# A change to a kernel

A Trainium2 kernel in raw Bass. Each change is traced through the code before it is run; then its result is given, and at the end why.

## The inputs

From the reference program:

~~~python
D_MODEL = 1024
BATCH = 1
SEQ = 256
DEPTH = 1
D_MIX = D_MODEL
ATTN_WIDTH = D_MIX // 2
HGRN_WIDTH = D_MIX - ATTN_WIDTH
ATTN_HEAD_DIM = 64
N_Q_HEADS = ATTN_WIDTH // ATTN_HEAD_DIM
N_KV_HEADS = 2
KV_WIDTH = N_KV_HEADS * ATTN_HEAD_DIM
WINDOW = 128
ATTN_BLOCK = 128
HGRN_HEAD_DIM = 128
N_HGRN_HEADS = HGRN_WIDTH // HGRN_HEAD_DIM
HGRN_CHUNK = 64
N_EXPERTS = 32
TOP_K = 4
D_EXPERT = D_MODEL
SWIGLU_LIMIT = 7.0
SWIGLU_ALPHA = 1.702
LN_EPS = 1e-5
RMS_EPS = 1e-6
DEEPNORM_ALPHA = (2.0 * DEPTH) ** 0.25
DEEPNORM_BETA = (8.0 * DEPTH) ** -0.25
IN_WIDTHS = (ATTN_WIDTH, KV_WIDTH, KV_WIDTH, HGRN_WIDTH, HGRN_WIDTH, HGRN_WIDTH, HGRN_WIDTH, HGRN_WIDTH)
IN_COLS = sum(IN_WIDTHS)
IN_SPLITS = tuple(int(c) for c in np.cumsum(IN_WIDTHS)[:-1])
kernel_name = 'hymba_swa_hgrn2_moe_encoder'
_drawn_inputs = setup_inputs
def setup_inputs(seed: int = 0) -> dict:
    key = jax.random.key(seed)
    ks = jax.random.split(key, 20)
    f32 = jnp.float32
    nrm = lambda k, shape, sc: jax.random.normal(k, shape, f32) * sc
    col_scale = jnp.concatenate([
        jnp.full((w,), sc, f32) for w, sc in zip(
            IN_WIDTHS, (1.0, 1.0, DEEPNORM_BETA, 1.0, DEEPNORM_BETA, 1.0, 1.0, 1.0))])
    return {
        'x': nrm(ks[0], (BATCH, SEQ, D_MODEL), 1.0),
        'emb_ln_g': 1.0 + nrm(ks[1], (D_MODEL,), 0.02),
        'emb_ln_b': nrm(ks[2], (D_MODEL,), 0.02),
        'w_in': nrm(ks[3], (DEPTH, D_MODEL, IN_COLS), D_MODEL ** -0.5) * col_scale,
        'attn_sink': nrm(ks[4], (DEPTH, N_Q_HEADS), 0.5),
        'hgrn_lb_logits': nrm(ks[5], (2, DEPTH + 1, HGRN_WIDTH), 0.1),
        'hgrn_norm_g': 1.0 + nrm(ks[6], (DEPTH, HGRN_WIDTH), 0.02),
        'w_out': nrm(ks[7], (DEPTH, D_MIX, D_MODEL), D_MIX ** -0.5 * DEEPNORM_BETA),
        'ln1_g': 1.0 + nrm(ks[8], (DEPTH, D_MODEL), 0.02),
        'ln1_b': nrm(ks[9], (DEPTH, D_MODEL), 0.02),
        'w_router': nrm(ks[10], (DEPTH, D_MODEL, N_EXPERTS), D_MODEL ** -0.5),
        'b_router': nrm(ks[11], (DEPTH, N_EXPERTS), 0.01),
        'w_up': nrm(ks[12], (DEPTH, N_EXPERTS, D_MODEL, 2 * D_EXPERT), D_MODEL ** -0.5),
        'b_up': nrm(ks[13], (DEPTH, N_EXPERTS, 2 * D_EXPERT), 0.01),
        'w_down': nrm(ks[14], (DEPTH, N_EXPERTS, D_EXPERT, D_MODEL), D_EXPERT ** -0.5 * DEEPNORM_BETA),
        'b_down': nrm(ks[15], (DEPTH, N_EXPERTS, D_MODEL), 0.01),
        'ln2_g': 1.0 + nrm(ks[16], (DEPTH, D_MODEL), 0.02),
        'ln2_b': nrm(ks[17], (DEPTH, D_MODEL), 0.02),
    }
def setup_inputs(seed=0):
    import zlib
    import numpy as np
    out = dict(_drawn_inputs(seed))
    spreads = {}
    factors = {'attn_sink': 4.59,
     'hgrn_norm_g': 4.64,
     'b_router': 2.935,
     'b_up': 8.0,
     'b_down': 8.0,
     'ln2_g': 2.864,
     'ln2_b': 2.874}
    for name, (base, spread) in spreads.items():
        noise = np.random.default_rng([zlib.crc32(name.encode()), seed]).standard_normal(out[name].shape)
        drawn = base * np.exp(spread * noise) if base else spread * noise
        out[name] = __import__('jax').numpy.asarray(drawn.astype(out[name].dtype))
    for name, factor in factors.items():
        out[name] = (out[name] * factor).astype(out[name].dtype)
    return out
~~~

## The kernel

This version passes the check below. Parts that the changes do not touch are left out, as marked.

~~~python
from contextlib import ExitStack
import concourse.bass as bass
from concourse import mybir
F32 = mybir.dt.float32
F32R = mybir.dt.float32r
BF16 = mybir.dt.bfloat16
I32 = mybir.dt.int32
U32 = mybir.dt.uint32
ALU = mybir.AluOpType
ACT = mybir.ActivationFunctionType
AX_X = mybir.AxisListType.X
P = 128
TOPK = 4
WINDOW = 128
HG_CHUNK = 64
# ... lines 16 to 21 left out
def counted(eng, sem):
    state = {"n": 0}
    def tick(ins):
        state["n"] += 1
        ins.then_inc(sem, 1)
    def settle():
        eng.wait_ge(sem, state["n"])
    def link(ins):
        tick(ins)
        settle()
    return link, tick, settle, state
def encoder_layer(nc, x, emb_ln_g, emb_ln_b, w_in, attn_sink, hgrn_lb_logits, hgrn_norm_g, w_out,
                  ln1_g, ln1_b, w_router, b_router, w_up, b_up, w_down, b_down, ln2_g, ln2_b, out):
    D = x.shape[2]
    KT = D // P
    TT = x.shape[1] // P
    TOK = TT * P
    NE = w_router.shape[2]
    FF = w_down.shape[2]
    HQ = attn_sink.shape[1]
    DH, NG = 64, 2
    QPG = HQ // NG
    HW = hgrn_norm_g.shape[1]
    NH = HW // P
    NC = TOK // HG_CHUNK
# ... lines 47 to 50 left out
    CW = 4 * FF
# ... lines 52 to 58 left out
    SPLIT = range(1, 7)
    with ExitStack() as ctx:
        def sb(name, shape, dt=F32):
            return ctx.enter_context(nc.sbuf_tensor(name, shape, dt))
        def sem(name):
            return ctx.enter_context(nc.semaphore(name))
        bank = [ctx.enter_context(nc.psum_tensor(f"bank{i}", [P, 512], F32)) for i in range(8)]
        BUFS = 11
# ... lines 67 to 73 stand in the diff
                nc.sbuf_tensor("wbuf", [P, 2, CW], F32) as wbuf, \
                nc.sbuf_tensor("tail_mem", [P, 2 * CW], F32) as tail_mem, \
                nc.sbuf_tensor("late", [P, CW], F32) as late:
# ... lines 77 to 79 left out
        halves = ring[:, :, :].rearrange("p c (a n) -> p (c a) n", a=2)
        hT = late[:, 0:KT * TOK].rearrange("p (k n) -> p k n", k=KT)
# ... lines 82 to 90 stand in the diff
        state3 = halves[:, 3, 0:1024].rearrange("p (d n) -> p d n", d=2)
        scanm = wide(7)
# ... lines 93 to 95 left out
        actT = bench[:, 1024:1536]
        bias = actT
# ... lines 98 to 104 stand in the diff
        glu, lin, sig = (bench[:, o:o + 512] for o in (1536, 3072, 3584))
        act_ = sig
# ... lines 107 to 116 left out
        def w_raw(u):
            i = u % WBUF // 2
            return (wbuf[:, i - 1, :] if i else bench)[:, u % 2 * 2048:(u % 2 + 1) * 2048]
# ... lines 120 to 126 stand in the diff
        lncat = tail_mem[:, 4 * NH * TOK:]
# ... lines 128 to 136 stand in the diff
        qaT = mixa[:, 1024:2048].rearrange("p (j n) -> p j n", j=HQ // 2)
        FIXED = NE - 2
# ... lines 139 to 164 left out
        st = sb("st", [P, TT, 2, 6])
        mv = sb("mv", [P, TT, 2])
# ... lines 167 to 173 stand in the diff
        m8 = sb("m8", [P, TT, 8])
        i8 = sb("i8", [P, TT, 8], U32)
# ... lines 176 to 187 left out
        ln1b = (glu, dist[:, :, :].rearrange("p t n -> p (t n)"))
        bsel = sb("bsel", [P, SLOTS], BF16)
# ... lines 190 to 200 stand in the diff
        win_in = [sem(f"win_in{i}") for i in range(WBUF)]
        proj_read = [sem(f"proj_read{i}") for i in range(len(GROUPS))]
# ... lines 203 to 209 left out
        STEPS = [("hT", 0, 0), ("hT", 0, 1), ("first", 0, 0), ("hT", 1, 0), ("hT", 1, 1), ("first", 0, 1), ("first", 1, 0)]
        STEPS += [("first", 1, 1), ("proj", "qa", 1), ("proj", "kv", 0)] + two_of("zf0") + two("score", 0) + two("score", 1)
        STEPS += two_of("zf1") + two("pT", 0) + two("score", 2)
        STEPS += two_of("qh") + two("pT", 1) + two("score", 3)
        STEPS += [("proj", "ih", 0), ("pv", 0, 0), ("proj", "ih", 1)] + two("pT", 2) + two("kpT", 0)
# ... lines 215 to 222 stand in the diff
        def job_is_done(eng, j):
            eng.wait_ge(s["job_done"], J[j] + 1)
        def job_is_read(eng, j):
            eng.wait_ge(job_read[J[j] % 4], J[j] // 4 + 1)
        def job_bank(j):
            return bank[J[j] % 4]
        def read(ins, j):
            ins.then_inc(job_read[J[j] % 4], 1)
        rank_bank = (bank[1], bank[6])
# ... lines 232 to 240 stand in the diff
            return ap.rearrange("p (h c n) -> p c h n", h=2, c=2)[:, c]
        def pair(name, c):
# ... lines 243 to 246 left out
        w_out_v = w_out[0].rearrange("(k p) n -> p k n", p=P)
# ... lines 248 to 286 left out
        def load_chunk(sp, n):
            sp.dma_start(buffer(n), source(*what(n))).then_inc(chunk_in[n % BUFS], 16)
# ... lines 289 to 297 left out
        def _(sp):
            for t in range(TT):
                sp.dma_start(X[:, t, :], x_v[:, t, :]).then_inc(s[f"x_in{t}"], 16)
            for u, (name, h) in enumerate(UNITS):
                if u == WBUF:
                    for i in range(3):
                        sp.dma_start(braw[i * NE:(i + 1) * NE, :], b_up[0]).then_inc(s["braw_in"], 16)
                if u >= WBUF:
                    sp.wait_ge(s["proj_done"], u - WBUF + 1)
# ... lines 307 to 310 left out
                sp.dma_start(w_raw(u).rearrange("p (k n) -> p k n", k=KT),
                             w_in_v[:, :, c0:c0 + 256]).then_inc(win_in[u % WBUF], 16)
# ... lines 313 to 348 stand in the diff
            for c in range(2):
                sp.dma_start(bias[c * SLOTS:c * SLOTS + NE, :], b_down[0][:, c * 512:(c + 1) * 512]).then_inc(s["bias_in"], 16)
# ... lines 351 to 383 left out
        def _(pool):
# ... lines 385 to 413 left out
                   allow_small_or_imprecise_dtypes=True))
# ... lines 415 to 420 stand in the diff
        CONSTS, EPS_CONSTS, IDENT_CONSTS = 12, 2, 3
        @block.scalar
        def _(act):
            a = nc.scalar
            link, tick, settle, _ = counted(act, s["act_step"])
# ... lines 426 to 437 left out
            act.wait_ge(s["consts"], EPS_CONSTS)
# ... lines 439 to 453 left out
            def high(u):
                act.wait_ge(win_in[u % WBUF], 16 * (u // WBUF + 1))
                if u - 4 in SPLIT:
                    act.wait_ge(s["proj_done"], u - 4 + 1)
                a.copy(w_high(u), w_raw(u)).then_inc(s["w_high_ready"], 1)
            high(1)
            for i in range(2):
                for t in range(TT):
                    job_is_read(act, ("hT", t, i))
                a.copy(h_high[:, 4 * i:4 * i + 4, :], hT[:, 4 * i:4 * i + 4, :]).then_inc(s["h_high_ready"], 1)
# ... lines 464 to 470 left out
            for i, g in enumerate((ln1_g, ln1_b)):
                act.dma_start(ln1rows[i * KT:(i + 1) * KT, :], g[0].rearrange("(k p) -> k p", p=P)).then_inc(s["ln1rows_in"], 16)
            act.wait_ge(s["lbm_ready"], 1)
            a.activation(lbe[:, :, :, :], lbe[:, :, :, :], ACT.Exp).then_inc(s["lb_exp"], 1)
            def sig_gate(d):
                name = f"zf{d}"
                unit_is_done(act, name)
                tick(a.activation(tiles_of(hg[d]["k"], 0), pair(name, 0), ACT.Sigmoid))
# ... lines 479 to 492 stand in the diff
                    sc = score[b % 2][:, j * TOK:(j + 1) * TOK]
                    tick(a.activation(sc, sc, ACT.Exp, bias=nm[:, b % 2, j:j + 1], scale=DH ** -0.5,
                                      accum_out=den[:, b % 2, j:j + 1]))
                settle()
                a.activation(es[:, b % 2, :], es[:, b % 2, :], ACT.Exp).then_inc(s["prob_ready"], 1)
            def probs_turned(b):
                if b == 2:
                    job_is_done(act, ("pv", 0, 0))
# ... lines 501 to 510 stand in the diff
                    read(a.copy(kpt(d)[:, t, :], job_bank(("kpT", d, t))[:, :]), ("kpT", d, t))
            def sig_out(t):
                unit_is_done(act, "zg")
                a.activation(gz[:, t, :], proj_bank("zg", t)[:, :], ACT.Sigmoid).then_inc(s["zg_sig"], 1)
# ... lines 515 to 520 stand in the diff
            unit_is_done(act, "qa")
            q4 = qaT.rearrange("p j n -> p (j n)")
            tick(a.copy(tiles_of(q4, 0), pair("qa", 0)))
            a.copy(tiles_of(q4, 1), pair("qa", 1)).then_inc(proj_read[GI["qa"]], 1)
# ... lines 525 to 533 left out
            log_gate(1)
            exps(0)
# ... lines 536 to 553 stand in the diff
                for h in range(NH):
                    w = slice(h * P, (h + 1) * P)
                    ins = a.activation(scanm[:, t * HW + h * P:t * HW + (h + 1) * P], job_bank(("o", t, 0))[:, w], ACT.Square,
                                       accum_out=ssq[:, t, h:h + 1])
# ... lines 558 to 567 stand in the diff
            turned("x1T", 1, 0)
            turned("x1T", 1, 1)
# ... lines 570 to 575 left out
            def tokens_out(p, b=0):
                act.wait_ge(s["gath_done"], p + 1)
                a.copy(xg, bank[b][:, :]).then_inc(s["xg_ready"], 1)
# ... lines 579 to 582 left out
            def activated(p):
                for n in range(2):
                    act.wait_ge(s["glu_ready"], 2 * p + n + 1)
                    w = slice(n * 256, n * 256 + 256)
                    a.activation(sig[:, w], glu[:, w], ACT.Sigmoid, scale=SIG_ALPHA).then_inc(s["sig_ready"], 1)
            def summed(used, b=2):
                act.wait_ge(s["chunk_used"], used)
                a.copy(ysb, bank[b][:, :]).then_inc(s["y_ready"], 1)
            def act_turned(p):
                act.wait_ge(s["actT_ps"], p + 1)
                a.copy(actT, bank[3][:, :]).then_inc(s["actT_ready"], 1)
            def gates_turned(p, b=2):
                act.wait_ge(s["put_ps"], p + 2)
                a.copy(putT[:, :], bank[b][:, 0:TOK]).then_inc(s["put_ready"], 1)
# ... lines 597 to 609 left out
            act.wait_ge(s["bias_in"], 32)
            act.sem_inc(s["put_ready"], 1)
            act.sem_inc(s["y_ready"], 1)
# ... lines 613 to 630 left out
        def _(dve):
            v = nc.vector
            link, tick, settle, vstate = counted(dve, s["dve_step"])
# ... lines 634 to 642 left out
            def centred(t):
                dve.wait_ge(s["std_ready"], t + 1)
                link(v.reciprocal(rstd[:, t:t + 1], rstd[:, t:t + 1]))
                v.tensor_scalar(X[:, t, :], X[:, t, :], mv[:, t, 0:1], rstd[:, t:t + 1], ALU.subtract,
                                ALU.mult).then_inc(s["h_ready"], 1)
# ... lines 648 to 650 left out
                    ins = v.tensor_scalar(hT[:, 4 + k, t * P:(t + 1) * P], job_bank(("hT", t, 1))[:, k * P:(k + 1) * P],
                                          embT[:, 0, 4 + k:5 + k], embT[:, 1, 4 + k:5 + k], ALU.mult, ALU.add)
# ... lines 653 to 660 left out
            dve.wait_ge(s["lb_ps"], 1)
# ... lines 662 to 670 left out
            def low(u):
                dve.wait_ge(s["w_high_ready"], u - SPLIT[0] + 1)
                v.tensor_tensor(w_low(u), w_raw(u), w_high(u).bitcast(F32), ALU.subtract).then_inc(s["w_low_ready"], 1)
            low(1)
            for i in range(2):
# ... lines 676 to 679 left out
                v.tensor_tensor(h_low[:, k4, :], hT[:, k4, :], h_high[:, k4, :].bitcast(F32),
                                ALU.subtract).then_inc(s["h_low_ready"], 1)
# ... lines 682 to 686 left out
            v.tensor_tensor(lbe[:, :, :, :], lbt[:, :, :, :],
                            lbs[:, :, :].unsqueeze(2).broadcast_to([P, 2, 2, NH]), ALU.subtract).then_inc(s["lbm_ready"], 1)
            dve.wait_ge(s["consts"], CONSTS)
# ... lines 690 to 710 left out
            dve.sem_inc(proj_read[GI["kv"]], 1)
            low(5)
            low(6)
            def bias_rest(r, n):
                dve.wait_ge(s["bup_split"], 2 * n - 1)
                v.tensor_tensor(braw[r, :], braw[r, :], bsplit16[r, :], ALU.subtract).then_inc(s["bias_left"], 1)
            def cseq(ap):
                return ap.rearrange("p (c n) -> p c n", n=HG_CHUNK)
            def gates(d):
                dve.wait_ge(proj_read[GI[f"zf{d}"]], 1)
                B = hg[d]
                for h in range(NH):
                    w = slice(h * TOK, (h + 1) * TOK)
# ... lines 724 to 741 stand in the diff
                tick(v.tensor_copy(tiles_of(qhT, 1), pair("qh", 1)))
                settle()
# ... lines 744 to 758 stand in the diff
                    job_is_done(dve, ("pT", b - 2, 1))
                for h in range(2):
# ... lines 761 to 779 left out
            def shared(b):
                dve.wait_ge(s["prob_ready"], b + 1)
                link(v.tensor_tensor(den[:, b % 2, :], den[:, b % 2, :], es[:, b % 2, :], ALU.add))
                link(v.reciprocal(rden[:, b % 2, :], den[:, b % 2, :]))
                sc = score[b % 2].rearrange("p (j n) -> p j n", j=QPG)
# ... lines 785 to 790 stand in the diff
                                           (maskF, maskB)[d][:, 0:HG_CHUNK].bitcast(I32).unsqueeze(1).broadcast_to([P, NH, HG_CHUNK]),
                                           job_bank(("aT", d, t))[:, 0:NH * HG_CHUNK].rearrange("p (h n) -> p h n", h=NH)),
                         ("aT", d, t))
            def states(d, i):
                job_is_done(dve, ("kv", d, i))
                ps, c = job_bank(("kv", d, i)), chunk_of(d, i)
                if i == 0:
                    ins = v.tensor_copy(S(d, 0), ps[:, :])
                else:
                    job_is_read(dve, ("kv", d, i - 1))
# ... lines 801 to 807 stand in the diff
                read(ins, ("kv", d, i))
# ... lines 809 to 823 left out
            unit_is_done(dve, "ih")
            tick(v.tensor_copy(ih[:, 0, :], proj_bank("ih", 0)[:, :]))
# ... lines 826 to 831 stand in the diff
            def each(i):
                return lnT[:, i, :].unsqueeze(2).broadcast_to([P, KT, NE])
            job_is_done(dve, ("lnT", 0, 0))
            link(v.tensor_copy(lnT[:, :, :], job_bank(("lnT", 0, 0))[:, 0:2 * KT].rearrange("p (m k) -> p m k", m=2)))
            dve.sem_inc(job_read[J["lnT", 0, 0] % 4], 1)
            dve.wait_ge(s["proj_done"], len(UNITS))
            link(v.tensor_tensor(wtmp, wr[:, :, :], each(1), ALU.mult))
            tick(v.tensor_reduce(gb[:, 1, :], wtmp.rearrange("p k e -> p e k"), AX_X, ALU.add))
# ... lines 840 to 856 stand in the diff
            link(v.tensor_scalar(gmean[:, :], gsum[:, 0:NE], 1.0 / D, None, ALU.mult))
            dve.sem_inc(job_read[J["gsum", 0, 0] % 4], 1)
            v.tensor_tensor(wr[:, :, :], wr[:, :, :], gmean[:, :].unsqueeze(1).broadcast_to([P, KT, NE]),
                            ALU.subtract).then_inc(s["router_in"], 1)
            for t in range(TT):
                dve.wait_ge(s["rms_std"], t + 1)
                link(v.reciprocal(rr[:, t, :], rr[:, t, :]))
                for h in range(NH):
                    tick(v.scalar_tensor_tensor(
                        out=rec[:, t, h * P:(h + 1) * P],
                        in0=job_bank(("o", t, 0))[:, h * P:(h + 1) * P],
                        scalar=rr[:, t, h:h + 1], in1=gz[:, t, h * P:(h + 1) * P], op0=ALU.mult, op1=ALU.mult))
# ... lines 869 to 877 stand in the diff
                there = aside[:, w] if t == 0 else X[:, t, w]
                v.scalar_tensor_tensor(out=there, in0=X[:, t, w], scalar=DEEP_ALPHA, in1=bank[4 + 2 * t + n][:, :],
                                       op0=ALU.mult, op1=ALU.add).then_inc(s["pre_ready"], 1)
# ... lines 881 to 895 left out
            def normed(t, n):
                w = slice(n * 512, n * 512 + 512)
                v.scalar_tensor_tensor(out=X[:, t, w], in0=X[:, t, w], scalar=rstd[:, t:t + 1],
                                       in1=ln1b[n], op0=ALU.mult, op1=ALU.add).then_inc(s["x1_ready"], 1)
            def logits(t):
# ... lines 901 to 908 left out
                v.tensor_reduce(mask[:, t, :], hot[:, 0, t, :, :].rearrange("p j e -> p e j"), AX_X,
                                ALU.add).then_inc(s["mask_ready"], 1)
            def keys(t):
# ... lines 912 to 915 left out
                v.tensor_scalar(key[:, t, :], key[:, t, :], -NOT_HERE, None, ALU.add).then_inc(s["key_ready"], 1)
# ... lines 917 to 919 left out
            dve.wait_ge(s["proj_done"], len(UNITS))
# ... lines 921 to 941 left out
            v.tensor_copy(bsel[:, :], trio[:, 0:1].broadcast_to([P, SLOTS])).then_inc(s["picked"], 1)
# ... lines 943 to 945 left out
            dve.sem_inc(s["top_ready"], 1)
# ... lines 947 to 954 left out
            v.tensor_reduce(gate[:, :, :], hot[:, 1, :, :, :].rearrange("p t j e -> p t e j"), AX_X,
                            ALU.add).then_inc(s["gate_ready"], 1)
# ... lines 957 to 960 left out
            v.tensor_reduce(cnt[:, 4:5], cnt[:, 1:4], AX_X, ALU.add).then_inc(s["ex_ready"], 1)
# ... lines 962 to 992 left out
            def expert_pass(p, here, following, first=False, last=False):
# ... lines 994 to 1011 left out
                for n in range(2):
# ... lines 1013 to 1015 left out
                    v.scalar_tensor_tensor(out=lin[:, w], in0=lin[:, w], scalar=1.0, in1=glu[:, w],
                                           op0=ALU.add, op1=ALU.mult).then_inc(s["dve_step"], 1)
# ... lines 1018 to 1034 left out
            for t in range(TT):
# ... lines 1036 to 1043 left out
                for n in range(2):
                    w = slice(n * 512, n * 512 + 512)
                    v.scalar_tensor_tensor(out=X[:, t, w], in0=X[:, t, w], scalar=rstd[:, t:t + 1],
                                           in1=ln2p[:, 1, w], op0=ALU.mult, op1=ALU.add).then_inc(s["y_normed"], 1)
        @block.tensor
        def _(pe):
            mm = nc.tensor.matmul
            tr = nc.tensor.transpose
            pe.wait_ge(s["consts"], IDENT_CONSTS)
# ... lines 1053 to 1060 left out
            def project(name, half):
# ... lines 1062 to 1074 left out
                def rounded(outs, columns=True):
                    high, low = (x.rearrange("p (k n) -> p k n", k=KT) for x in (w_high(u), w_low(u)))
                    for i, (wp, hp) in enumerate(((high, h_high), (low, h_high), (high, h_low))):
                        if i == 0:
                            pe.wait_ge(s["w_high_ready"], u - SPLIT[0] + 1)
                            pe.wait_ge(s["h_high_ready"], 2)
                        elif i == 1:
                            pe.wait_ge(s["w_low_ready"], u - SPLIT[0] + 1)
# ... lines 1083 to 1103 left out
                ins.then_inc(s["proj_done"], 1)
            def first_unit(t, i):
# ... lines 1106 to 1113 left out
                if (t, i) == (1, 1):
                    ins.then_inc(s["proj_done"], 1)
# ... lines 1116 to 1132 stand in the diff
                    ins.then_inc(s["mix_half"], 1)
            def chunk_rows(c):
                return slice(HG_CHUNK * (c % 2), HG_CHUNK * (c % 2) + HG_CHUNK)
            def recur(o, t):
# ... lines 1137 to 1146 left out
                pe.wait_ge(s["S_ready"], 2)
# ... lines 1148 to 1156 left out
            def scores_of(b):
                t, g = BATCH[b]
                for q in range(2):
                    for i in range(2):
# ... lines 1161 to 1163 left out
                        if q == 1:
                            ins.then_inc(s["job_done"], 1)
            def chunk_states(i):
                for h in range(NH):
                    w = slice(h * P, (h + 1) * P)
                    for d in range(2):
# ... lines 1170 to 1172 left out
                        if h == NH - 1:
                            ins.then_inc(s["job_done"], 1)
            for step in STEPS:
                kind, d, i = step
# ... lines 1177 to 1198 left out
                if kind in ("score", "kv") and J[step] >= 3:
                    pe.wait_ge(job_read[(J[step] + 1) % 4], (J[step] + 1) // 4)
                if J[step] >= 4:
                    pe.wait_ge(job_read[J[step] % 4], J[step] // 4)
                keep_warm(b, WARM.get(step, (0, 0))[0])
                if step == ("hT", 0, 0):
                    pe.wait_ge(s["rows_in"], 48)
                    tr(bank[7][:, 0:32], rows[:, :], ident[0:32, 0:32]).then_inc(s["lb_ps"], 1)
                keep_warm(b, WARM.get(step, (0, 0))[1])
                if kind == "hT":
                    pe.wait_ge(s["h_ready"], d + 1)
# ... lines 1210 to 1214 left out
                elif kind == "catT":
                    pe.wait_ge(s["rec_cat"], d - 1)
# ... lines 1217 to 1318 left out
            def up_weights(p, c):
                if isinstance(p, int):
                    by, count = landed[up_at(p, c)]
# ... lines 1322 to 1325 left out
            def down_weights(p, c, last):
# ... lines 1327 to 1330 left out
                if isinstance(p, int):
                    by, count = landed[down_at(p, c)]
# ... lines 1333 to 1463 left out
    for i, (shape, dtype) in enumerate(_OUTS):
# ... lines 1465 to 1470 left out
~~~

## The check

Each version is built for the chip and then run in the instruction-level simulator with its race detector on. The run must end, and the outputs must be finite and agree with the reference within bounds. A version can fail by a data race, a semaphore race, a deadlock, NaN or inf, wrong values, a read of memory that it has not written, or a refusal by the build. The simulator fills memory that was never written with NaN and refuses most reads of bytes that still belong to an earlier tile.

## Change 1, to the kernel above

~~~diff
--- before.py
+++ after.py
@@ -67,7 +67,8 @@
         with nc.sbuf_tensor("bench_r", [P, 1, CW], F32R) as bench_r, \
                 nc.sbuf_tensor("ring_r", [P, CHUNKS, CW], F32R) as ring_r, \
                 nc.sbuf_tensor("wbuf_r", [P, 2, CW], F32R) as wbuf_r, \
-                nc.sbuf_tensor("tail_r", [P, 2 * CW], F32R) as tail_r:
+                nc.sbuf_tensor("tail_r", [P, 2 * CW], F32R) as tail_r, \
+                nc.sbuf_tensor("late_r", [P, CW], F32R) as late_r:
             pass
         with nc.sbuf_tensor("bench3", [P, 1, CW], F32) as bench3, \
                 nc.sbuf_tensor("ring", [P, CHUNKS, CW], F32) as ring, \
@@ -82,9 +83,7 @@
         half = ring[:, :, :].rearrange("p c (a n) -> p (c a) n", a=4)
         def wide(i):
             return half[:, i, :]
-        hg = [dict(k=wide(8 + d * 4), C=wide(9 + d * 4), qrel=wide(10 + d * 4), krel=wide(11 + d * 4),
-                   A=wide(20 + d * 2), qe=wide(21 + d * 2), Dl=wide(16 + d * 2), kp=wide(17 + d * 2))
-              for d in range(2)]
+        hg = [dict(k=wide(8 + d), qrel=wide(10 + d), qe=wide(12 + d), krel=wide(14 + d), kp=wide(17 + d)) for d in range(2)]
         score = [wide(0), wide(1)]
         probT = [wide(2), wide(3)]
         state = halves[:, 2, :].rearrange("p (d i n) -> p d i n", d=2, i=2)
@@ -98,7 +97,7 @@
         bup = bench[:, 2048:3072]
         bup16 = bup.bitcast(BF16)
         braw = halves[0:3 * NE, 2, :]
-        bsplit = halves[:, 3, 0:1024]
+        bsplit = wide(16)
         bsplit16 = bsplit.bitcast(BF16)
         aside = bench[:, 3072:4096]
         ln1g = bench[:, 512:1536]
@@ -120,7 +119,7 @@
         halves_r = ring_r[:, :, :].rearrange("p c (a n) -> p (c a) n", a=2)
         h_high, h_low = (tail_r[:, o:o + KT * TOK].rearrange("p (k n) -> p k n", k=KT) for o in (2 * NH * TOK, 4 * NH * TOK + 2 * D))
         def w_high(u):
-            return halves_r[:, 6 + (u - SPLIT[0]) % 4, :]
+            return halves_r[:, (10, 11, 8, 9)[(u - SPLIT[0]) % 4], :]
         def w_low(u):
             i = u % WBUF // 2
             return (wbuf_r[:, i - 1, :] if i else bench_r[:, 0, :])[:, u % 2 * 2048:(u % 2 + 1) * 2048]
@@ -128,9 +127,13 @@
         lnp = lncat[:, 0:2 * D].rearrange("p (i n) -> p i n", i=2)
         ln2p = ring[:, 0, 0:2 * D].rearrange("p (i n) -> p i n", i=2)
         kpad = lnp[:, 0, :].rearrange("p (g o n) -> p g o n", g=NG, o=2)
-        attT = lncat[:, 2 * D:3 * D].rearrange("p (k n) -> p k n", n=TOK)
-        rec = lncat[:, 3 * D:4 * D].rearrange("p (t n) -> p t n", t=TT)
         mixa = tail_mem[:, 0:4 * NH * TOK]
+        attT = mixa[:, 1024:2048].rearrange("p (k n) -> p k n", n=TOK)
+        rec = mixa[:, 0:1024].rearrange("p (t n) -> p t n", t=TT)
+        att_low = tail_r[:, 1024:2048].rearrange("p (k n) -> p k n", n=TOK)
+        rec_low = tail_r[:, 2048:3072].rearrange("p (t k n) -> p t k n", t=TT, k=4)
+        cat_high = late_r[:, 0:KT * TOK].rearrange("p (k n) -> p k n", k=KT)
+        out_high = (ring_r[:, 5, :], tail_r[:, CW:2 * CW])
         qhT = mixa[:, 0:1024]
         ih = mixa[:, 3072:4096].rearrange("p (t n) -> p t n", t=TT)
         gz = mixa[:, 2048:3072].rearrange("p (t n) -> p t n", t=TT)
@@ -167,7 +170,7 @@
         rstd = sb("rstd", [P, TT])
         mx = sb("mx", [P, QPG])
         nm, den, es, rden = (sb(n, [P, 2, QPG]) for n in ("nm", "den", "es", "rden"))
-        decay = sb("decay", [P, 2, NH * NC])
+        edge = sb("edge", [P, 2, 3, NH * NC])
         ssq = sb("ssq", [P, TT, NH])
         rr = sb("rr", [P, TT, NH])
         lg = sb("lg", [P, TT, NE])
@@ -190,11 +193,12 @@
         trio = sb("trio", [P, NE])
         putT = sb("putT", [P, TOK])
         names = ("x_in0 x_in1 emb_in rows_in ln1_in ln2_in par_in "
-                 "wout_in bias_in braw_in bias_left bup_split bup_in zeroed consts h_ready lb_ps proj_done job_done logf_ready logf_in exps_in "
+                 "att_out_in rec_out_in bias_in braw_in bias_left bup_split bup_in zeroed consts h_ready lb_ps proj_done job_done logf_ready logf_in exps_in "
                  "k_ready var_ready std_ready zg_sig mx_ready prob_ready prob_shared rec_cat rms_std mix_half "
                  "mix_done hT_params h_high_ready h_low_ready w_high_ready w_low_ready ln1rows_in gsum_in router_in pre_ready x1_ready logit_done top_ready g4_ready mask_ready gate_ready "
                  "rank_done ex_ready route_done key_ready sel_ready plan_ps plan_ready lbm_ready lb_exp "
                  "kpT_ready aT_ready S_ready chunk_used picked put_ps gath_done xg_ready xT_ps actT_ps "
+                 "out_high_ready out_low_ready att_high_ready att_low_ready rec_high_ready rec_low_ready "
                  "half_in0 half_in1 last_in0 last_in1 scat_done plan_read put_ready xT_ready actT_ready y_ready glu_ready lin_ready sig_ready act_ready "
                  "y_normed stored dve_step act_step pool_step tail_step").split()
         s = {n: sem(n) for n in names}
@@ -215,8 +219,8 @@
         STEPS += [("proj", "zg", 0)] + two("kpT", 1) + two("aT", 0) + two("aT", 1) + [("lnT", 0, 0)] + two("pT", 3)
         STEPS += [("proj", "zg", 1), ("pv", 1, 0), ("kv", 0, 0), ("kv", 1, 0)]
         STEPS += [("kv", 0, 1), ("kv", 1, 1), ("mix", 1, (0, 0)), ("kv", 0, 2), ("kv", 1, 2), ("mix", 1, (0, 1)), ("gsum", 0, 0)]
-        STEPS += [("o", 0, 0), ("mix", 0, (0, 0)), ("mix", 0, (0, 1)), ("catT", 2, 0), ("o", 1, 0)]
-        STEPS += [("mix", 0, (1, 0)), ("catT", 3, 0), ("mix", 0, (1, 1)), ("mix", 1, (1, 0)), ("mix", 1, (1, 1))]
+        STEPS += [("o", 0, 0), ("o", 1, 0), ("mix", 0, (0, 0)), ("catT", 2, 0), ("mix", 0, (0, 1)), ("catT", 3, 0)]
+        STEPS += [("mix", 0, (1, 0)), ("mix", 0, (1, 1)), ("mix", 1, (1, 0)), ("mix", 1, (1, 1))]
         STEPS += two("x1T", 0) + two("x1T", 1) + two("logit", 0) + two("logit", 1)
         jobs = [x for x in STEPS if x[0] not in ("first", "proj", "mix", "logit")]
         J = {j: n for n, j in enumerate(jobs)}
@@ -232,9 +236,9 @@
         def proj_bank(name, i):
             return bank[4 + 2 * (GI[name] % 2) + i]
         def kpt(d):
-            return hg[d]["Dl"].rearrange("p (t n) -> p t n", t=TT)
+            return hg[d]["k"].rearrange("p (t n) -> p t n", t=TT)
         def a_of(d):
-            return hg[d]["A"][:, 0:TT * NH * HG_CHUNK].rearrange("p (t h n) -> p t h n", t=TT, h=NH)
+            return hg[d]["krel"][:, 0:TT * NH * HG_CHUNK].rearrange("p (t h n) -> p t h n", t=TT, h=NH)
         def unit_is_done(eng, name, half=1):
             eng.wait_ge(s["proj_done"], UI[name, half if (name, 1) in UI else 0] + 1)
         def tiles_of(ap, c):
@@ -313,36 +317,33 @@
             sp.wait_ge(s["proj_done"], len(UNITS) - 3)
             for g in range(NG):
                 sp.dma_start(wbuf[g * DH:(g + 1) * DH, 0, :].rearrange("p (k n) -> p k n", k=QPG),
-                             w_out[0][g * QPG * DH:(g + 1) * QPG * DH, :].rearrange("(k p) n -> p k n", p=DH)).then_inc(s["wout_in"], 16)
+                             w_out[0][g * QPG * DH:(g + 1) * QPG * DH, :].rearrange("(k p) n -> p k n", p=DH)).then_inc(s["att_out_in"], 16)
             sp.wait_ge(s["proj_done"], len(UNITS) - 1)
-            sp.dma_start(wbuf[:, 1, :].rearrange("p (k n) -> p k n", k=4), w_out_v[:, 4:8, :]).then_inc(s["wout_in"], 16)
-            job_is_done(sp, ("aT", 1, TT - 1))
-            load_chunk(sp, 2)
+            sp.dma_start(wbuf[:, 1, :].rearrange("p (k n) -> p k n", k=4), w_out_v[:, 4:8, :]).then_inc(s["rec_out_in"], 16)
             sp.wait_ge(s["bup_split"], 4)
             sp.wait_ge(s["zeroed"], 1)
             sp.dma_start(bup, bsplit).then_inc(s["bup_in"], 16)
-            load_chunk(sp, 3)
             sp.wait_ge(s["proj_done"], len(UNITS))
             sp.wait_ge(s["mx_ready"], len(BATCH))
             sp.dma_start(ln1g, ln1_g[0].partition_broadcast(P)).then_inc(s["ln1_in"], 16)
             for i, half in enumerate(ln1b):
                 sp.dma_start(half, ln1_b[0][i * 512:(i + 1) * 512].partition_broadcast(P)).then_inc(s["ln1_in"], 16)
-            for t in range(TT):
-                job_is_read(sp, ("pv", t, 0))
+            job_is_done(sp, ("pv", 1, 0))
             load_chunk(sp, 0)
             job_is_done(sp, ("kv", 1, NC - 2))
+            load_chunk(sp, 2)
+            sp.wait_ge(s["bup_in"], 16)
             load_chunk(sp, 4)
+            job_is_done(sp, ("o", 1, 0))
+            load_chunk(sp, 3)
+            sp.wait_ge(s["rec_cat"], TT)
+            load_chunk(sp, 1)
             sp.wait_ge(s["mix_half"], TT)
-            load_chunk(sp, 6)
-            sp.wait_ge(s["job_done"], J["o", 1, 0] + 1)
-            load_chunk(sp, 5)
-            sp.wait_ge(s["rec_cat"], TT)
-            for n in (1, 8):
+            for n in (5, 6):
                 load_chunk(sp, n)
-            sp.wait_ge(s["job_done"], J["catT", 3, 0] + 1)
-            load_chunk(sp, 9)
             sp.wait_ge(s["mix_done"], 2 * TT)
-            load_chunk(sp, 7)
+            for n in (7, 8, 9):
+                load_chunk(sp, n)
             sp.wait_ge(s["x1_ready"], 2 * TT)
             load_chunk(sp, 10)
             sp.wait_ge(s["zeroed"], 2)
@@ -415,6 +416,7 @@
             const(g.memset(esel[:, :], 0.0))
             const(g.memset(putT[:, :], 0.0))
             zero, _, _, _ = counted(pool, s["zeroed"])
+            pool.wait_ge(s["proj_done"], 4)
             zero(g.memset(bsplit[3 * NE:P, :], 0.0))
             pool.wait_ge(s["x1_ready"], 2 * TT)
             zero(g.memset(bias, 0.0))
@@ -479,14 +481,13 @@
                 a.activation(tiles_of(hg[d]["k"], 1), pair(name, 1), ACT.Sigmoid).then_inc(proj_read[GI[name]], 1)
             def log_gate(d):
                 act.wait_ge(s["logf_ready"], d + 1)
-                a.activation(hg[d]["C"], hg[d]["qe"], ACT.Ln).then_inc(s["logf_in"], 1)
+                a.activation(hg[d]["krel"], hg[d]["qe"], ACT.Ln).then_inc(s["logf_in"], 1)
             def exps(d):
-                act.wait_ge(s["exps_in"], 2 * d + 1)
-                a.activation(hg[d]["qrel"], hg[d]["A"], ACT.Exp).then_inc(s["k_ready"], 1)
-                a.activation(hg[d]["krel"], hg[d]["A"], ACT.Exp, scale=-1.0).then_inc(s["k_ready"], 1)
-                act.wait_ge(s["exps_in"], 2 * d + 2)
-                a.activation(hg[d]["kp"], hg[d]["Dl"], ACT.Exp).then_inc(s["k_ready"], 1)
-                a.activation(hg[d]["qe"], hg[d]["C"], ACT.Exp).then_inc(s["k_ready"], 1)
+                act.wait_ge(s["exps_in"], d + 1)
+                a.activation(edge[:, d, :, :], edge[:, d, :, :], ACT.Exp).then_inc(s["k_ready"], 1)
+                a.activation(hg[d]["qrel"], hg[d]["krel"], ACT.Exp).then_inc(s["k_ready"], 1)
+                act.wait_ge(s["k_ready"], 3 * d + 2)
+                a.activation(hg[d]["krel"], hg[d]["krel"], ACT.Exp, scale=-1.0).then_inc(s["k_ready"], 1)
             def probs(b):
                 act.wait_ge(s["mx_ready"], b + 1)
                 for j in range(QPG):
@@ -501,10 +502,14 @@
                 for h in range(2):
                     job_is_done(act, ("pT", b, h))
                     read(a.copy(probT[b % 2][:, h * 512:(h + 1) * 512], job_bank(("pT", b, h))[:, :]), ("pT", b, h))
-            def attended(t):
-                job_is_done(act, ("pv", t, 0))
-                read(a.copy(attT[:, :, t * P:(t + 1) * P],
-                            job_bank(("pv", t, 0))[:, :].rearrange("p (k n) -> p k n", k=QPG)), ("pv", t, 0))
+            def turned_to(dst, kind, i):
+                job_is_done(act, (kind, i, 0))
+                return a.copy(dst, job_bank((kind, i, 0))[:, :].rearrange("p (k n) -> p k n", k=4))
+            def out_high_part(half):
+                act.wait_ge(s[("att_out_in", "rec_out_in")[half]], (32, 16)[half])
+                for i in range(2):
+                    w = slice(i * CW // 2, (i + 1) * CW // 2)
+                    a.copy(out_high[half][:, w], wbuf[:, half, w]).then_inc(s["out_high_ready"], 1)
             def k_turned(d):
                 job_is_done(act, ("kpT", d, TT - 1))
                 for t in range(TT):
@@ -515,6 +520,7 @@
             def bias_part(r, n):
                 if n == 0:
                     act.wait_ge(s["braw_in"], 48)
+                    act.wait_ge(s["proj_done"], 4)
                 else:
                     act.wait_ge(s["bias_left"], n)
                 a.copy(bsplit16[r, :], braw[r, :]).then_inc(s["bup_split"], 1)
@@ -536,18 +542,23 @@
             probs(2)
             probs_turned(1)
             exps(1)
-            attended(0)
+            read(turned_to(attT[:, :, 0:P], "pv", 0), ("pv", 0, 0))
             probs(3)
             probs_turned(2)
             k_turned(0)
+            out_high_part(0)
+            k_turned(1)
             bias_part(slice(NE, 2 * NE), 1)
             bias_part(slice(2 * NE, 3 * NE), 1)
-            k_turned(1)
             probs_turned(3)
             bias_part(slice(2 * NE, 3 * NE), 2)
-            attended(1)
+            unit_is_done(act, "zg")
+            turned_to(cat_high[:, 0:4, P:2 * P], "pv", 1).then_inc(s["att_high_ready"], 1)
+            job_is_read(act, ("pv", 0, 0))
+            a.copy(cat_high[:, 0:4, 0:P], attT[:, :, 0:P]).then_inc(s["att_high_ready"], 1)
             sig_out(0)
             sig_out(1)
+            out_high_part(1)
             preload(ACT.Sqrt)
             for t in range(TT):
                 job_is_done(act, ("o", t, 0))
@@ -558,10 +569,8 @@
                     tick(ins)
                 settle()
                 a.activation(rr[:, t, :], ssq[:, t, :], ACT.Sqrt, bias=epsc[:, 1:2], scale=1.0 / P).then_inc(s["rms_std"], 1)
-                if t == 0:
-                    job_is_done(act, ("catT", 2, 0))
-                    read(a.copy(hT[:, 4:8, 0:P], job_bank(("catT", 2, 0))[:, :].rearrange("p (k n) -> p k n", k=4)),
-                         ("catT", 2, 0))
+            for t in range(TT):
+                turned_to(cat_high[:, 4:8, t * P:(t + 1) * P], "catT", 2 + t).then_inc(s["rec_high_ready"], 1)
             ln_std(1, 0)
             turned("x1T", 0, 0)
             turned("x1T", 0, 1)
@@ -724,18 +733,20 @@
                     tick(v.tensor_scalar(B["qe"][:, w], B["k"][:, w], oml[:, d, h:h + 1], lb[:, d, h:h + 1], ALU.mult, ALU.add))
                 settle()
                 v.tensor_scalar(B["k"], B["qe"], -1.0, 1.0, ALU.mult, ALU.add).then_inc(s["logf_ready"], 1)
+            def along(d, i):
+                return edge[:, d, i, :].unsqueeze(2).broadcast_to([P, NH * NC, HG_CHUNK])
             def rescaled(d):
                 B = hg[d]
                 dve.wait_ge(s["logf_in"], d + 1)
                 way = slice(None, None, -1) if d else slice(None)
-                link(v.tensor_tensor_scan(B["C"][:, way], scanm, B["C"][:, way], 0.0, ALU.mult, ALU.add))
+                link(v.tensor_tensor_scan(B["krel"][:, way], scanm, B["krel"][:, way], 0.0, ALU.mult, ALU.add))
                 last, ref = (HG_CHUNK - 1, HG_CHUNK // 2) if d == 0 else (0, HG_CHUNK - 1 - HG_CHUNK // 2)
-                C3 = cseq(B["C"])
-                shape = [P, NH * NC, HG_CHUNK]
-                v.tensor_tensor(cseq(B["A"]), C3, C3[:, :, ref:ref + 1].broadcast_to(shape),
-                                ALU.subtract).then_inc(s["exps_in"], 1)
-                v.tensor_tensor(cseq(B["Dl"]), C3[:, :, last:last + 1].broadcast_to(shape), C3,
-                                ALU.subtract).then_inc(s["exps_in"], 1)
+                C3 = cseq(B["krel"])
+                tick(v.tensor_copy(edge[:, d, 0, :], C3[:, :, ref]))
+                tick(v.tensor_copy(edge[:, d, 2, :], C3[:, :, last]))
+                tick(v.tensor_tensor(edge[:, d, 1, :], C3[:, :, last], C3[:, :, ref], ALU.subtract))
+                settle()
+                v.tensor_tensor(C3, C3, along(d, 0), ALU.subtract).then_inc(s["exps_in"], 1)
             def q_in():
                 unit_is_done(dve, "qh")
                 tick(v.tensor_copy(tiles_of(qhT, 0), pair("qh", 0)))
@@ -744,15 +755,12 @@
                 dve.sem_inc(proj_read[GI["qh"]], 1)
             def scaled(d):
                 B = hg[d]
-                dve.wait_ge(s["k_ready"], 4 * d + 4)
-                last = HG_CHUNK - 1 if d == 0 else 0
-                tick(v.tensor_copy(decay[:, d, :], cseq(B["qe"])[:, :, last]))
-                v.tensor_tensor(B["kp"], B["kp"], B["k"], ALU.mult).then_inc(s["kpT_ready"], 1)
+                dve.wait_ge(s["k_ready"], 3 * d + 3)
+                v.tensor_tensor(B["krel"], B["krel"], B["k"], ALU.mult).then_inc(s["aT_ready"], 1)
                 v.tensor_tensor(B["qrel"], B["qrel"], qhT, ALU.mult).then_inc(s["aT_ready"], 1)
-                v.tensor_tensor(B["krel"], B["krel"], B["k"], ALU.mult).then_inc(s["aT_ready"], 1)
-                tick(v.memset(a_of(d), 0.0))
-                settle()
-                v.tensor_tensor(B["qe"], B["qe"], qhT, ALU.mult).then_inc(s["S_ready"], 1)
+                dve.wait_ge(s["aT_ready"], 2 * d + 2)
+                v.tensor_tensor(cseq(B["kp"]), cseq(B["krel"]), along(d, 1), ALU.mult).then_inc(s["kpT_ready"], 1)
+                v.tensor_tensor(cseq(B["qe"]), cseq(B["qrel"]), along(d, 0), ALU.mult).then_inc(s["S_ready"], 1)
             def scores(b):
                 t, g = BATCH[b]
                 if b >= 2:
@@ -785,6 +793,8 @@
                 v.tensor_tensor(sc, sc, rden[:, b % 2, :].unsqueeze(2).broadcast_to([P, QPG, TOK]),
                                 ALU.mult).then_inc(s["prob_shared"], 1)
             def masked(d):
+                job_is_done(dve, ("aT", d, TT - 1))
+                link(v.memset(a_of(d), 0.0))
                 for t in range(TT):
                     job_is_done(dve, ("aT", d, t))
                     read(v.copy_predicated(a_of(d)[:, t, :, :],
@@ -801,7 +811,7 @@
                     for h in range(NH):
                         w = slice(h * P, (h + 1) * P)
                         ins = v.scalar_tensor_tensor(out=S(d, i)[:, w], in0=S(d, i - 1)[:, w],
-                                                     scalar=decay[:, d, h * NC + c:h * NC + c + 1], in1=ps[:, w],
+                                                     scalar=edge[:, d, 2, h * NC + c:h * NC + c + 1], in1=ps[:, w],
                                                      op0=ALU.mult, op1=ALU.add)
                         if h < NH - 1:
                             tick(ins)
@@ -826,6 +836,17 @@
             v.tensor_copy(ih[:, 1, :], proj_bank("ih", 1)[:, :]).then_inc(proj_read[GI["ih"]], 1)
             shared(3)
             bias_rest(slice(0, 3 * NE), 1)
+            def out_low_part(half, i):
+                dve.wait_ge(s["out_high_ready"], 2 * half + i + 1)
+                w = slice(i * CW // 2, (i + 1) * CW // 2)
+                v.tensor_tensor(wbuf_r[:, half, w], wbuf[:, half, w], out_high[half][:, w].bitcast(F32),
+                                ALU.subtract).then_inc(s["out_low_ready"], 1)
+            def turned_low(dst, kind, i, high, ready, count):
+                dve.wait_ge(s[f"{ready}_high_ready"], count)
+                return v.tensor_tensor(dst, job_bank((kind, i, 0))[:, :].rearrange("p (k n) -> p k n", k=4),
+                                       high.bitcast(F32), ALU.subtract)
+            out_low_part(0, 0)
+            out_low_part(0, 1)
             masked(0)
             masked(1)
             bias_rest(slice(2 * NE, 3 * NE), 2)
@@ -840,17 +861,24 @@
             link(v.tensor_tensor(wr[:, :, :], wr[:, :, :], each(0), ALU.mult))
             link(v.tensor_reduce(gb[:, 0, :], wr[:, :, :].rearrange("p k e -> p e k"), AX_X, ALU.add))
             dve.sem_inc(s["gsum_in"], 1)
-            dve.wait_ge(s["bup_in"], 16)
-            states(0, 0)
-            states(1, 0)
+            job_is_done(dve, ("pv", 1, 0))
+            att_high = cat_high[:, 0:4, :]
+            ins = turned_low(att_low[:, :, P:2 * P], "pv", 1, att_high[:, :, P:2 * P], "att", 1)
+            read(ins, ("pv", 1, 0))
+            dve.sem_inc(s["att_low_ready"], 1)
+            dve.wait_ge(s["bup_split"], 4)
+            for i in range(NC - 1):
+                for d in range(2):
+                    states(d, i)
+            dve.wait_ge(s["att_high_ready"], 2)
+            v.tensor_tensor(att_low[:, :, 0:P], attT[:, :, 0:P], att_high[:, :, 0:P].bitcast(F32),
+                            ALU.subtract).then_inc(s["att_low_ready"], 1)
             for t in range(TT):
                 dve.wait_ge(s["zg_sig"], t + 1)
                 link(v.tensor_tensor(gz[:, t, :], gz[:, t, :], proj_bank("zg", t)[:, :], ALU.mult))
                 link(v.tensor_tensor(gz[:, t, :], gz[:, t, :], normg[:, :], ALU.mult))
             dve.sem_inc(proj_read[GI["zg"]], 1)
-            for i in range(1, NC - 1):
-                for d in range(2):
-                    states(d, i)
+            out_low_part(1, 0)
             job_is_done(dve, ("gsum", 0, 0))
             gsum = job_bank(("gsum", 0, 0))
             tick(v.tensor_tensor(br[:, :], gsum[:, NE:2 * NE], br[:, :], ALU.add))
@@ -869,9 +897,12 @@
                 settle()
                 dve.sem_inc(s["rec_cat"], 1)
                 dve.sem_inc(job_read[J["o", t, 0] % 4], 1)
-            job_is_done(dve, ("catT", 3, 0))
-            read(v.tensor_copy(hT[:, 4:8, P:2 * P], job_bank(("catT", 3, 0))[:, :].rearrange("p (k n) -> p k n", k=4)),
-                 ("catT", 3, 0))
+                if t == 0:
+                    out_low_part(1, 1)
+            for t in range(TT):
+                job_is_done(dve, ("catT", 2 + t, 0))
+                read(turned_low(rec_low[:, t, :, :], "catT", 2 + t, cat_high[:, 4:8, t * P:(t + 1) * P], "rec", t + 1),
+                     ("catT", 2 + t, 0))
             def summed(t, n):
                 dve.wait_ge(s["mix_done"], 2 * t + n + 1)
                 w = slice(n * 512, n * 512 + 512)
@@ -1116,17 +1147,26 @@
             def mix_out(t, part_, n):
                 if part_ == 0 and n == 0:
                     pe.wait_ge(proj_read[GI["zg" if t == 0 else "ih"]], 1)
-                    pe.wait_ge(s["wout_in"], 48)
-                if n == 0:
-                    if part_ == 0:
-                        for i in range(TT):
-                            job_is_read(pe, ("pv", i, 0))
+                tok = slice(t * P, (t + 1) * P)
+                c_high = cat_high[:, 4 * part_:4 * part_ + 4, tok]
+                c_low = rec_low[:, t, :, :] if part_ else att_low[:, :, tok]
+                for i, (wp, cp) in enumerate(((out_high[part_], c_high), (wbuf_r[:, part_, :], c_high),
+                                              (out_high[part_], c_low))):
+                    if i == 0:
+                        pe.wait_ge(s["out_high_ready"], 2 * part_ + 2)
+                        if part_:
+                            pe.wait_ge(s["rec_high_ready"], t + 1)
+                        else:
+                            pe.wait_ge(s["att_high_ready"], 2 - t)
+                    elif i == 1:
+                        pe.wait_ge(s["out_low_ready"], 2 * part_ + 2)
+                    elif part_:
+                        job_is_read(pe, ("catT", 2 + t, 0))
                     else:
-                        job_is_read(pe, ("catT", 2 + t, 0))
-                for k in range(4 * part_, 4 * part_ + 4):
-                    ins = mm(bank[4 + 2 * t + n][:, :], (attT if part_ == 0 else hT)[:, k, t * P:(t + 1) * P],
-                             wbuf[:, k // 4, (k % 4) * D + n * 512:(k % 4) * D + (n + 1) * 512],
-                             start=(k == 0), stop=(k == KT - 1))
+                        pe.wait_ge(s["att_low_ready"], 2 - t)
+                    for k in range(4):
+                        ins = mm(bank[4 + 2 * t + n][:, :], cp[:, k, :], wp[:, k * D + n * 512:k * D + (n + 1) * 512],
+                                 start=(part_ == 0 and i == 0 and k == 0), stop=(part_ == 1 and i == 2 and k == 3))
                 if part_ == 1:
                     ins.then_inc(s["mix_done"], 1)
                 elif n == 1:
~~~

### Trace

1. The hunks, in diff order.
   - Aliases: `late_r` is added and `hg` is repacked to k 8/9, qrel 10/11, qe 12/13, krel 14/15, kp 17/18. `bsplit` becomes `wide(16)` and `w_high` uses halves 10, 11, 8, 9.
   - `attT`, `rec`, `att_low` and `rec_low` move into `mixa`. `cat_high` lies over `hT`; `out_high` lies over ring chunk 5 and tail 4096:8192.
   - `decay` becomes `edge`. Semaphores: one is removed and eight are added.
   - STEPS: `o 1` moves ahead of the `mix 0` steps. `kpt` becomes k and `a_of` becomes krel.
   - SP: the chunk loads are re-gated.
   - Pool and ACT wait for `proj_done` 4; the exps, copies and high parts on ACT are new.
   - DVE: `rescaled`, `scaled`, `masked`, the low parts and the order of states change.
   - PE: `mix_out` makes three passes.

2. Alias order. Both `with` blocks list bench, ring, wbuf, tail and late with equal byte sizes, so `late_r` lands on `late`. `edge` takes 2·3·16·4 = 384 bytes against 128 for `decay`, a growth of 256 bytes. Seven net semaphores are few against the 256 on the core, of which some are reserved.

3. Does `w_high` collide with the repacked names? The units are qa 0,1; kv 2; zf0 3,4; zf1 5,6; qh 7,8; ih 9,10; zg 11,12.
   - `w_high(3)` covers wide 16,17 and `w_high(4)` covers wide 18,19.
   - `bsplit` (16) is written after `proj_done` 4, so unit 3 has finished.
   - kp0 and kp1 are written in `scaled`, which descends from both halves of zf0, count 5.
   - `w_high(5)` reuses half 10 after count 2, and `w_high(6)` half 11 after count 3. All are ordered.
   - The place of `bias_part(...,0)` on ACT is left out.

4. Gate arithmetic. `edge` holds ref, last−ref and last, and is then exponentiated. krel becomes C−ref, qrel its exp, and krel then exp(ref−C).
   - kp = krel·k·exp(last−ref), which is exp(last−C)·k. qe = qrel·q·exp(ref), which is exp(C)·q. Both match the old quantities.
   - The index h·4+c matches `cseq` over h·256+c·64.
   - In `exps`, increments 3d+1 and 3d+2 come before krel is overwritten, and the wait `3 * d + 2` proves that qrel has read it. DVE then waits 3d+3.
   - The products wait `2 * d + 2` on `aT_ready`, so the same-engine read-after-write has its semaphore.

5. Could `masked` clear krel under the PE? It first waits for `("aT", d, TT - 1)`, which is after both transposed score jobs of that d. `link` settles the memset. `kpt` overwrites k only after kpT, which needs kp, which needs krel·k. Closed.

6. Job numbers: pv0 16, pT2 17-18, kpT 19-22, aT 23-26, lnT 27, pT3 28-29, pv1 30, kv 31-36, gsum 37, o 38-39, catT 40-41, x1T from 42.
   - Bank by mod 4: aT(1,0)=25 needs 21 read, given by `k_turned(1)`, which ACT now runs before it waits on `bias_left`. lnT needs 23, from `masked(0)`.
   - DVE reaches `masked(0)` after `out_low_part(0,*)`. Those need `out_high_part(0)`, which needs `att_out_in`, issued at count 10. SP issues it before it blocks on `bup_split`.
   - `bup_split`: 1, then two parts give 3; `bias_rest(...,2)` waits 3 and the last part gives 4. No cycle.

7. `attT` lies over `qaT`. pv0 is job 16 and score 3 is jobs 14-15, so every score matmul has completed before ACT writes. `rec` lies over `qhT`, last read in `scaled`. `rec_low` lies over `gz`, and both `rec` tiles are settled before it is written. `cat_high` is written after `unit_is_done(act, "zg")`, count 13, when no projection still reads `hT`.

8. pv1 has two readers. ACT copies bank 2 and increments `att_high_ready`. DVE waits 1, reads the bank and alone increments `job_read`. So the two engines never share the bank, and kv(1,1)=34 waits for the DVE count 8.

9. The suspicious line is `dve.sem_inc(s["att_low_ready"], 1)`, straight after `read(ins, ("pv", 1, 0))` with no settle. The Trainium skill's PSUM page says that a sequencer increment can fire while the engine instruction is still in flight.
   - Can PE read `att_low` for t=1 too early? The first reader is `("mix", 1, (0, 0))`. Before it in STEPS stands kv(1,1), job 34, which waits `job_read[2] >= 8`.
   - Job 30 is the eighth reader of bank 2 (30//4+1 = 8), and that increment rides on the very `tensor_tensor`. The bytes have landed by then.
   - For t=0 the second increment is attached to its own instruction. The early increment orders nothing alone, but nothing depends on it alone.

10. In-place halves. `att_low[:, :, 0:P]` overwrites the same elements of `attT` after `att_high_ready` 2, when ACT has read them. `out_low_part(half,i)` waits 2·half+i+1, and ACT increments in that order. Count 1 frees columns 0:2048 of wbuf 0, and count 4 the last part of wbuf 1.

11. `out_high[1]` covers tail 4096:8192, which held `kpad` and `h_low`. ACT writes it after zg and pv1 are done, so scores and split projections are over. Other users of `lnp` stand in left-out lines.

12. PE and DVE after pv1. DVE sets att_low 1, then runs states for i=0..2.
    - states i=2 needs kv jobs that follow mix(1,(0,0)), whose needs are `proj_read` of ih at 1, out_high 2, out_low 2, att_high 1 and att_low 1, all already given.
    - o0 and o1 then run without DVE's zg products, because mix 0 comes later. ACT reaches Square after `out_high_part(1)`, whose input was sent at count 12.
    - catT 40 needs 36 read and catT 41 needs gsum 37 read, both before the rec loop. ACT and DVE read each catT in turn through `rec_high_ready`, and PE waits on DVE's read. The run advances.

13. Accumulation: per bank, `start` falls only on part 0, pass 0, k=0, and `stop` on part 1, pass 2, k=3. Four distinct banks hold four groups. The three products high·high, low·high and high·low sum to nearly fp32.

14. Chunk loads.
    - 0 (score, probT) goes after pv1; 2 (k, qrel) and 4 (bsplit, kp) after kv(1,2), with `bup_in` 16 for 4.
    - 3 (qe, krel) goes after o1, and 1 (states, scanm) after `rec_cat` 2, which follows the Square writes.
    - 5 and 6 follow both `mix_half`, and 7 to 9 follow `mix_done` 4. Under the buffer order implied by the old gates, each last reader is covered.
    - States now wait `bup_split` 4 instead of `bup_in`. That is right, because they overlap `braw` but no longer `bsplit`.

15. Weighing: no printed line gives a failure. The riskiest access is PE's read of `att_low` for t=1, closed by kv(1,1)'s wait for `job_read[2]` at 8. What remains open is hidden placement, of `bias_part(...,0)` and of `lnp` users. The forecast is a pass.

Verdict before the run: it passes the check (chance of passing: 77 in 100).

### Result

The version passed the check. It also gave the right result on a Trainium2 chip.

## Why change 1 passed

A near version failed with a semaphore race:

~~~text
SemaphoreRace: SP (I-83) increments semaphore 107:wout_in from 32 to 48 and is not ordered after Activation (I-661)'s wait for it >= 32, which can be met by SP (I-80) (incremented it to 16), SP (I-81) (incremented it to 32) and also by SP (I-81) (incremented it to 32) and this update: on hardware the wait may pass after either.
~~~

From that version to this one:

~~~diff
--- before.py
+++ after.py
@@ -194,5 +194,5 @@
         putT = sb("putT", [P, TOK])
         names = ("x_in0 x_in1 emb_in rows_in ln1_in ln2_in par_in "
-                 "wout_in bias_in braw_in bias_left bup_split bup_in zeroed consts h_ready lb_ps proj_done job_done logf_ready logf_in exps_in "
+                 "att_out_in rec_out_in bias_in braw_in bias_left bup_split bup_in zeroed consts h_ready lb_ps proj_done job_done logf_ready logf_in exps_in "
                  "k_ready var_ready std_ready zg_sig mx_ready prob_ready prob_shared rec_cat rms_std mix_half "
                  "mix_done hT_params h_high_ready h_low_ready w_high_ready w_low_ready ln1rows_in gsum_in router_in pre_ready x1_ready logit_done top_ready g4_ready mask_ready gate_ready "
@@ -318,7 +318,7 @@
             for g in range(NG):
                 sp.dma_start(wbuf[g * DH:(g + 1) * DH, 0, :].rearrange("p (k n) -> p k n", k=QPG),
-                             w_out[0][g * QPG * DH:(g + 1) * QPG * DH, :].rearrange("(k p) n -> p k n", p=DH)).then_inc(s["wout_in"], 16)
+                             w_out[0][g * QPG * DH:(g + 1) * QPG * DH, :].rearrange("(k p) n -> p k n", p=DH)).then_inc(s["att_out_in"], 16)
             sp.wait_ge(s["proj_done"], len(UNITS) - 1)
-            sp.dma_start(wbuf[:, 1, :].rearrange("p (k n) -> p k n", k=4), w_out_v[:, 4:8, :]).then_inc(s["wout_in"], 16)
+            sp.dma_start(wbuf[:, 1, :].rearrange("p (k n) -> p k n", k=4), w_out_v[:, 4:8, :]).then_inc(s["rec_out_in"], 16)
             sp.wait_ge(s["bup_split"], 4)
             sp.wait_ge(s["zeroed"], 1)
@@ -507,5 +507,5 @@
                 return a.copy(dst, job_bank((kind, i, 0))[:, :].rearrange("p (k n) -> p k n", k=4))
             def out_high_part(half):
-                act.wait_ge(s["wout_in"], (32, 48)[half])
+                act.wait_ge(s[("att_out_in", "rec_out_in")[half]], (32, 16)[half])
                 for i in range(2):
                     w = slice(i * CW // 2, (i + 1) * CW // 2)
~~~

The place most easily broken is the w_out input. The old kernel put three DMAs on `wout_in`, and PE waited for 48, the whole total, so no later increment could stand in for a missing one.

The split product needs half 0 of `wbuf` earlier. ACT copies it in `out_high_part(0)`, while SP issues the `wbuf[:, 1, :]` load after only `sp.wait_ge(s["proj_done"], len(UNITS) - 1)`. Nothing orders that load after ACT's wait or after the two half-0 loads that the wait counts.

In the near version that wait was `(32, 48)[half]` on `wout_in`. The message names it: I-83 takes the semaphore from 32 to 48 and is not ordered after Activation I-661's wait for 32, which I-80 and I-81, or I-81 and I-83, can meet. The Trainium skill's DMA page gives the rule: engines finish independently, so with two DMAs in flight on one semaphore a later DMA's increments can fill the count while earlier data is missing. ACT could then copy stale half-0 weights.

The line `act.wait_ge(s[("att_out_in", "rec_out_in")[half]], (32, 16)[half])` keeps it right. Only the two half-0 loads raise `att_out_in`, total 32, and one load raises `rec_out_in`, total 16. Each wait asks for its full total. The near version on a chip: not run.

The trace in hindsight. The forecast was right. Steps 5, 9 and 12 carry it: the aliases, `att_low` and the PE order are closed by counts that recompute, job 30 and `job_read[2]` at 8 among them.

The trace missed the nearest risk. Step 6 uses `att_out_in` only to exclude a cycle and never asks which DMAs can meet its 32; step 12 only notes when the `rec_out_in` load was sent. Steps 3 and 11 rested on left-out lines, and step 14 on a buffer order "implied by the old gates". The simulator pass and the right chip result show no fault from the hidden `bias_part` placement, the `lnp` users or the chunk order.

To carry over. When a change makes an engine wait for part of a group of DMAs that share one semaphore, check whether a later DMA on it is ordered after that wait or after the DMAs that the wait counts. If it is ordered after neither, the wait is sound only when it asks for the full total of every DMA that may be in flight on that semaphore.
